# A change to a kernel

A Trainium2 kernel in Tile. Each change is traced through the code before it is run; then its result is given, and at the end why.

## The inputs

From the reference program:

~~~python
D_MODEL = 1024
BATCH = 1
SEQ = 1024
DEPTH = 1
CHUNK = 64
NORM_EPS = 1e-6
BRANCH_WIDTH = D_MODEL // 2
N_BRANCH = 3
GLA_HEADS = 4
GLA_DK = BRANCH_WIDTH // GLA_HEADS
GLA_DV = BRANCH_WIDTH // GLA_HEADS
GLA_RANK = 16
GLA_GATE_NORM = 16.0
S5_GROUP_CH = 16
S5_GROUPS = BRANCH_WIDTH // S5_GROUP_CH
S5_STATE = 64
S5_WIDTH = S5_GROUPS * S5_GROUP_CH
ML_HEADS = 4
ML_DH = BRANCH_WIDTH // ML_HEADS
ML_CONV = 4
D_FF = 2816
FFN_CONV = 3
GLA_QK = GLA_HEADS * GLA_DK
GLA_V = GLA_HEADS * GLA_DV
ML_W = ML_HEADS * ML_DH
IN_SPLITS = (GLA_QK, GLA_QK, GLA_V, GLA_RANK, GLA_V, S5_WIDTH,
             ML_W, ML_W, ML_W, ML_HEADS, ML_HEADS, ML_W, N_BRANCH * D_MODEL)
D_IN = sum(IN_SPLITS)
SPLIT_POINTS = tuple(int(v) for v in np.cumsum(IN_SPLITS)[:-1])
kernel_name = "hybrid_gla_s5_mlstm_convffn"
~~~

The reference program's inputs, by name, type and shape:

~~~text
x: float32 [1, 1024, 1024]
norm_mix_pre: float32 [1, 1024]
norm_mix_post: float32 [1, 1024]
norm_ffn_pre: float32 [1, 1024]
norm_ffn_post: float32 [1, 1024]
w_in: float32 [1, 1024, 7704]
gla_w_gk: float32 [1, 16, 512]
gla_b_gk: float32 [1, 512]
gla_norm: float32 [1, 128]
gla_w_proj: float32 [1, 512, 1024]
s5_a_re: float32 [1, 32, 64]
s5_a_im: float32 [1, 32, 64]
s5_log_dt: float32 [1, 32]
s5_b_re: float32 [1, 32, 64, 16]
s5_b_im: float32 [1, 32, 64, 16]
s5_c_re: float32 [1, 32, 16, 64]
s5_c_im: float32 [1, 32, 16, 64]
s5_d: float32 [1, 32, 16]
s5_w_glu: float32 [1, 512, 512]
s5_b_glu: float32 [1, 512]
s5_w_proj: float32 [1, 512, 1024]
ml_conv_w: float32 [1, 4, 1024]
ml_conv_b: float32 [1, 1024]
ml_b_i: float32 [1, 4]
ml_b_f: float32 [1, 4]
ml_w_proj: float32 [1, 512, 1024]
w_out: float32 [1, 1024, 1024]
ffn_w_up: float32 [1, 1024, 2816]
ffn_w_gate: float32 [1, 1024, 2816]
ffn_conv_w: float32 [1, 3, 2816]
ffn_conv_b: float32 [1, 2816]
ffn_w_down: float32 [1, 2816, 1024]
~~~

## The kernel

This version passes the check below. Parts that the changes do not touch are left out, as marked.

~~~python
import math
from contextlib import ExitStack
import concourse.bass as bass
import concourse.tile as tile
from concourse import mybir
from concourse._compat import with_exitstack
from concourse.masks import make_identity
F32 = mybir.dt.float32
F32R = mybir.dt.float32r
I32 = mybir.dt.int32
AF = mybir.ActivationFunctionType
ALU = mybir.AluOpType
AX = mybir.AxisListType
PSUM = bass.MemoryType.PSUM
DRAM = bass.MemoryType.DRAM
S = 1024
D = 1024
W = 512
RAW = 1
H = 4
DH = 128
DFF = 2816
NF = DFF // 128
EPS = 1e-6
C_Q, C_K, C_V, C_LR, C_R, C_SU = 0, 512, 1024, 1536, 1552, 2064
C_MQ, C_MK, C_MV, C_MI, C_MF, C_MO, C_G = 2576, 3088, 3600, 4112, 4116, 4120, 4632
@with_exitstack
def hybrid_layer(ctx: ExitStack, tc: tile.TileContext, a, out, dbg=None):
    nc = tc.nc
    pe, dve, act, pool, sync = nc.tensor, nc.vector, nc.scalar, nc.gpsimd, nc.sync
    const = ctx.enter_context(tc.tile_pool(name="const", bufs=1))
    wpool = ctx.enter_context(tc.tile_pool(name="w", bufs=2))
    small = ctx.enter_context(tc.tile_pool(name="small", bufs=4))
    ps2 = ctx.enter_context(tc.tile_pool(name="ps2", bufs=2, space=PSUM))
    ps1 = ctx.enter_context(tc.tile_pool(name="ps1", bufs=1, space=PSUM))
    dram = ctx.enter_context(tc.tile_pool(name="dram", bufs=1, space=DRAM))
    def big():
        return ps2.tile([128, 2, 512], F32, tag="z", name="z")
    def bank(shape):
        return ps1.tile(shape, F32, tag="m", name="m", bufs=3)
    def bank2(shape):
        return ps1.tile(shape, F32, tag="q", name="q", bufs=1)
    ident = const.tile([128, 128], F32, name="ident")
    make_identity(nc, ident)
    neghalf = const.tile([128, 8], F32, name="neghalf")
    pool.memset(neghalf, -0.5)
    pow_ins = []
    def rstd_of(ssq, n, width):
        r = small.tile([128, n], F32, tag="rstd", name="rstd")
        pool.tensor_scalar(r, ssq, 1.0 / width, EPS, op0=ALU.mult, op1=ALU.add)
        pow_ins.append(pool.tensor_tensor(r, r, neghalf[:, 0:n], op=ALU.pow))
        return r
    def after(first, then):
        tc.add_manual_dep(first.ins, then.ins.name,
                          mybir.DependencyInfo(mybir.DependencyClass.NoSync, mybir.DependencyReason.DATA),
                          reason="order")
    def split(hi, lo, src):
        act.copy(hi, src)
        dve.tensor_tensor(lo, src, hi.bitcast(F32), op=ALU.subtract)
    def load_w(srcs, rows, cols, step=0):
        raw = wpool.tile([128, rows, cols], F32, tag="raw", name="raw", bufs=RAW)
        hi = wpool.tile([128, rows, cols], F32R, tag="hi", name="hi")
        lo = wpool.tile([128, rows, cols], F32R, tag="lo", name="lo")
        for dst, src in srcs(raw):
            sync.dma_start(dst, src)
        for k in range(0, rows, step or rows):
            ks = slice(k, k + (step or rows))
            split(hi[:, ks, :], lo[:, ks, :], raw[:, ks, :])
        return hi, lo
    def col_tiles(w, cols):
        n = len(cols)
        return load_w(
            lambda raw: [
                (raw[:, :, i * 128:(i + 1) * 128],
                 w[:, c:c + 128].rearrange("(k p) c -> p k c", p=128))
                for i, c in enumerate(cols)
            ],
            w.shape[0] // 128, n * 128)
    def wide_tile(w, c0, n):
        return load_w(lambda raw: [(raw, w[:, c0:c0 + n].rearrange("(k p) c -> p k c", p=128))],
                      w.shape[0] // 128, n)
    def chan_major(wt, i, xh, xl, split_n=False):
        hi, lo = wt
        nk = hi.shape[1]
        ps = big()
        c = slice(i * 128, (i + 1) * 128)
        for ns in (((0,), (1,)) if split_n else ((0, 1),)):
            for k in range(nk):
                for p, (l, r) in enumerate(((hi, xh), (hi, xl), (lo, xh))):
                    for n in ns:
                        pe.matmul(ps[:, n, :], l[:, k, c], r(k, n),
                                  start=(k == 0 and p == 0), stop=(k == nk - 1 and p == 2))
        return ps
    def flat(ps):
        return ps.rearrange("p a b -> p (a b)")
    v_dram = [dram.tile([8, 128, W], F32, name=f"v{b}") for b in range(2)]
    su_dram = dram.tile([8, 128, W], F32, name="su")
    y_dram = [dram.tile([128, S], F32, name=f"y{j}") for j in range(4)]
    mg_dram = [dram.tile([128, S], F32, name=f"mg{j}") for j in range(8)]
    o_dram = [[dram.tile([128, S], F32, name=f"o{b}_{j}") for j in range(H)] for b in range(3)]
    x1_dram = [dram.tile([128, D], F32, name=f"x1_{i}") for i in range(8)]
    phase1 = ExitStack()
    up = phase1.enter_context(tc.tile_pool(name="u", bufs=1))
    uh = up.tile([128, 8, S], F32R, name="uh")
    ul = up.tile([128, 8, S], F32R, name="ul")
    evp = phase1.enter_context(tc.tile_pool(name="ev", bufs=2))
    s5p = phase1.enter_context(tc.tile_pool(name="s5", bufs=1))
    mc = phase1.enter_context(tc.tile_pool(name="mc", bufs=1))
    gp = phase1.enter_context(tc.tile_pool(name="g", bufs=14))
    def g(shape, dt=F32):
        return gp.tile(shape, dt, tag="g", name="g")
    def q4(shape):
        return s5p.tile(shape, F32, tag="q4", name="q4", bufs=9)
    def u_hi(k, n):
        return uh[:, k, n * 512:(n + 1) * 512]
    def u_lo(k, n):
        return ul[:, k, n * 512:(n + 1) * 512]
    w_in = a["w_in"][0]
    def transpose_split(src, hi_of, lo_of):
        for hf in range(2):
            ps = bank([128, 4, 128])
            for k in range(4):
                pe.transpose(ps[:, k, :], src[:, (hf * 4 + k) * 128:(hf * 4 + k + 1) * 128], ident)
            act.copy(hi_of(hf), ps)
            dve.tensor_tensor(lo_of(hf), ps, hi_of(hf).bitcast(F32), op=ALU.subtract)
    def tok_mm(wt, i, lhs, put, c0):
        hi, lo = wt
        ps = big()[:, 0, 0:hi.shape[2]]
        for k in range(8):
            for p, (l, r) in enumerate(((uh, hi), (ul, hi), (uh, lo))):
                pe.matmul(ps, lhs(l, k, i), r[:, k, :],
                          start=(k == 0 and p == 0), stop=(k == 7 and p == 2))
        put(i, c0, ps)
    def tok_lhs(l, k, i):
        return l[:, k, i * 128:(i + 1) * 128]
    def su_lhs(l, k, j):
        return l[:, k, j::8]
    def put_dram(dst):
        def put(i, c0, ps):
            n = min(ps.shape[1], W - c0)
            t = evp.tile([128, n], F32, tag="ev", name="ev")
            act.copy(t, ps[:, 0:n])
            sync.dma_start(dst[i, :, c0:c0 + n], t)
            if n < ps.shape[1]:
                act.copy(lif[:, i, :], ps[:, n:])
        return put
    lif = mc.tile([128, 8, 24], F32, name="lif")
    VN = 268
    def load_x(i):
        xt = g([128, D])
        for hf in range(2):
            c = slice(hf * 512, (hf + 1) * 512)
            sync.dma_start(xt[:, c], a["x"][0, i * 128:(i + 1) * 128, c])
        return xt
    ones = mc.tile([128, 128], F32, name="ones")
    pool.memset(ones, 1.0)
    grow = g([1, D])
    sync.dma_start(grow, a["norm_mix_pre"][0:1, :])
    xts = [load_x(0)]
    vw = [load_w(lambda raw: [(raw[:, k:k + 2, :],
                               w_in[k * 128:(k + 2) * 128, C_V:C_V + VN].rearrange("(k p) c -> p k c", p=128))
                              for k in range(0, 8, 2)], 8, VN, 2)]
    xts += [load_x(i) for i in range(1, 3)]
    gain = g([128, D])
    for hf in range(2):
        ps = bank([128, 512])
        pe.matmul(ps, ones[0:1, :], grow[:, hf * 512:(hf + 1) * 512], start=True, stop=True)
        act.copy(gain[:, hf * 512:(hf + 1) * 512], ps)
    for i in range(10):
        if i < 8:
            xt = xts[i]
            xn = g([128, D])
            ssq = small.tile([128, 1], F32, tag="ssq", name="ssq")
            act.activation(xn, xt, AF.Square, accum_out=ssq)
            r = rstd_of(ssq, 1, D)
            dve.scalar_tensor_tensor(out=xn, in0=xt, scalar=r[:, 0:1], in1=gain,
                                     op0=ALU.mult, op1=ALU.mult)
            t = slice(i * 128, (i + 1) * 128)
            transpose_split(xn, lambda hf: uh[:, hf * 4:hf * 4 + 4, t],
                            lambda hf: ul[:, hf * 4:hf * 4 + 4, t])
            if i + 3 < 8:
                xts.append(load_x(i + 3))
            if i == 0:
                vw.append(load_w(lambda raw: [
                    (raw[:, :, 0:260], w_in[:, C_V + VN:C_V + VN + 260].rearrange("(k p) c -> p k c", p=128)),
                    (raw[:, :, 260:268], w_in[:, C_MI:C_MI + 8].rearrange("(k p) c -> p k c", p=128))], 8, VN, 2))
            tok_mm(vw[0], i, tok_lhs, put_dram(v_dram[0]), 0)
        if i >= 2:
            tok_mm(vw[1], i - 2, tok_lhs, put_dram(v_dram[0]), VN)
    triu = mc.tile([128, 128], F32, name="triu")
    pool.affine_select(triu, ones, pattern=[[1, 128]], compare_op=ALU.is_ge, fill=0.0,
                       base=0, channel_multiplier=-1)
    sgn = mc.tile([128, 1], F32, name="sgn")
    pool.memset(sgn[0:64], 1.0)
    pool.memset(sgn[64:128], -1.0)
    sgnpi = mc.tile([128, 1], F32, name="sgnpi")
    twopi = 2.0 * math.pi * (1.0 - 2.0 ** -22)
    pool.memset(sgnpi[0:64], twopi)
    pool.memset(sgnpi[64:128], -twopi)
    rows = g([64, 128])
    pool.memset(rows, 0.0)
    sync.dma_start(rows[0:32], a["ml_conv_w"][0].rearrange("t (j p) -> (t j) p", p=128))
    sync.dma_start(rows[32:40], a["ml_conv_b"][0].rearrange("(j p) -> j p", p=128))
    sync.dma_start(rows[40:44], a["gla_b_gk"][0].rearrange("(j p) -> j p", p=128))
    sync.dma_start(rows[44:48], a["s5_b_glu"][0].rearrange("(j p) -> j p", p=128))
    sync.dma_start(rows[48:49], a["gla_norm"])
    ps = bank([128, 64])
    pe.transpose(ps, rows, ident[0:64, 0:64])
    cols = mc.tile([128, 64], F32, name="cols")
    dve.tensor_copy(cols, ps)
    ngk = mc.tile([128, 4], F32, name="ngk")
    dve.tensor_scalar(ngk, ps[:, 40:44], -1.0, None, op0=ALU.mult)
    half = mc.tile([128, 64], F32, name="half")
    dve.tensor_scalar(half, ps, 0.5, None, op0=ALU.mult)
    frow = g([88, 128])
    sync.dma_start(frow[0:66], a["ffn_conv_w"][0].rearrange("t (j p) -> (t j) p", p=128))
    sync.dma_start(frow[66:88], a["ffn_conv_b"][0].rearrange("(j p) -> j p", p=128))
    ps = bank([128, 88])
    pe.transpose(ps, frow, ident[0:88, 0:88])
    fcol = const.tile([128, 88], F32, name="fcol")
    dve.tensor_copy(fcol, ps)
    cmask = mc.tile([128, S], mybir.dt.bfloat16, name="cmask")
    pool.memset(cmask, 1.0)
    pool.memset(cmask.rearrange("p (c l) -> p c l", l=64)[:, :, 0:1], 0.0)
    pmask = g([128, 128])
    pool.tensor_copy(pmask, triu)
    pool.memset(pmask[0:64, 64:128], 0.0)
    imask = mc.tile([128, 1, 128], I32, name="imask")
    dve.tensor_copy(imask[:, 0, :], pmask)
    scz_t = g([128, 2, 4, 128])
    pool.memset(scz_t, 0.0)
    lrx = g([128, S], F32R)
    pool.memset(lrx.bitcast(F32), 0.0)
    for e in range(2):
        ps = bank([16, 4, 128])
        for q in range(4):
            pe.transpose(ps[:, q, :], lif[:, e * 4 + q, 0:16], ident)
        t = slice(e * 512, (e + 1) * 512)
        z = ps.rearrange("p a b -> p (a b)")
        act.copy(lrx[0:16, t], z)
        act.copy(lrx[64:80, t], z)
        dve.tensor_tensor(lrx[32:48, t], z, lrx[0:16, t].bitcast(F32), op=ALU.subtract)
    wgr = g([128, W])
    pool.memset(wgr, 0.0)
    for o in (0, 32, 64):
        sync.dma_start(wgr[o:o + 16, :], a["gla_w_gk"][0])
    wg = mc.tile([128, W], F32R, name="wg")
    wgl = g([128, W], F32R)
    split(wg, wgl, wgr)
    dve.tensor_copy(wg[64:96, :], wgl[64:96, :].bitcast(F32))
    def gla_gates(h):
        ps = big()
        for n in range(2):
            pe.matmul(ps[:, n, :], wg[:, h * 128:(h + 1) * 128], lrx[:, n * 512:(n + 1) * 512],
                      start=True, stop=True)
        z = flat(ps)
        bias = cols[:, 40 + h:41 + h]
        ax, mn, b = g([128, S]), g([128, S]), g([128, S])
        dve.tensor_scalar(mn, z, bias, 0.0, op0=ALU.add, op1=ALU.min)
        dve.scalar_tensor_tensor(out=ax, in0=mn, scalar=2.0, in1=z, op0=ALU.mult, op1=ALU.subtract)
        act.activation(ax, ax, AF.Exp, bias=ngk[:, h:h + 1])
        act.activation(ax, ax, AF.Ln, bias=1.0)
        dve.tensor_tensor(mn, mn, ax, op=ALU.subtract)
        dve.tensor_tensor_scan(b, cmask, mn, 0.0, op0=ALU.mult, op1=ALU.add)
        b3 = b.rearrange("p (c l) -> p c l", l=64)
        dve.tensor_tensor(mn.rearrange("p (c l) -> p c l", l=64),
                          b3[:, :, 63:64].to_broadcast([128, 16, 64]), b3, op=ALU.subtract)
        act.activation(ax, b, AF.Exp, scale=1.0 / 16)
        dec = small.tile([128, 16], F32, tag="dec", name="dec")
        act.copy(dec, ax[:, 63::64])
        act.activation(b, b, AF.Exp, scale=-1.0 / 16)
        act.activation(mn, mn, AF.Exp, scale=1.0 / 16)
        return ax, b, mn, dec
    def silu2(ps):
        t = g([128, S])
        act.activation(t, flat(ps), AF.Tanh, scale=0.5)
        dve.scalar_tensor_tensor(out=t, in0=t, scalar=1.0, in1=flat(ps), op0=ALU.add, op1=ALU.mult)
        return t
    def gla_inner(h, E, r2):
# ... lines 280 to 282 left out
        kt = g([128, 8, 128])
        for hf in range(2):
            ps = bank([128, 4, 128])
            for q in range(4):
                pr = hf * 4 + q
                pe.transpose(ps[:, q, :], kd[:, pr * 128:(pr + 1) * 128], ident)
            act.copy(kt[:, hf * 4:hf * 4 + 4, :], ps)
        for hf in range(2):
            ps = bank([128, 4, 128])
            for q in range(4):
                t = slice((hf * 4 + q) * 128, (hf * 4 + q + 1) * 128)
                pe.matmul(ps[:, q, :], ki[:, t], qd[:, t], start=True, stop=True)
            dve.copy_predicated(scz_t[:, hf], imask.to_broadcast([128, 4, 128]), ps)
        yield
        st = [g([128, 8, 128]) for _ in range(2)]
        pool.memset(st[0][:, 0, :], 0.0)
        for c in range(15):
# ... lines 300 to 302 left out
            pe.matmul(kv[:, c % 4, :], kt[p0:p0 + 64, pr, :], vt[p0:p0 + 64, pr, :],
                      start=True, stop=True)
            dve.scalar_tensor_tensor(
                out=st[(c + 1) // 8][:, (c + 1) % 8, :], in0=st[c // 8][:, c % 8, :],
                scalar=dec[:, c:c + 1], in1=kv[:, c % 4, :], op0=ALU.mult, op1=ALU.add)
        os_ = [g([128, 2, 4, 128]) for _ in range(2)]
        for hf in range(2):
            pa = bank([128, 4, 128])
            for q in range(4):
                pe.matmul(pa[:, q, :], scz_t[:, hf, q, :], vt[:, hf * 4 + q, :], start=True, stop=True)
            act.copy(os_[hf][:, 0], pa)
        yield
        yield
        for hf in range(2):
            oo, sq = os_[hf][:, 0], os_[hf][:, 1]
            pb = bank([128, 4, 128])
            for q in range(4):
                for e in range(2):
                    c = (hf * 4 + q) * 2 + e
                    pe.matmul(pb[e * 64:(e + 1) * 64, q, :], qd[:, c * 64:(c + 1) * 64],
                              st[c // 8][:, c % 8, :], start=True, stop=True)
            dve.tensor_tensor(oo, oo, pb, op=ALU.add)
            pool.tensor_tensor(sq, oo, oo, op=ALU.mult)
            ssq = small.tile([128, 4], F32, tag="ssq4", name="ssq4")
            dve.tensor_reduce(ssq, sq, axis=AX.X, op=ALU.add)
            rs = rstd_of(ssq, 4, DH)
            dve.tensor_tensor(oo, oo, rs.unsqueeze(2).to_broadcast([128, 4, 128]), op=ALU.mult)
        yield
        for hf in range(2):
            po = bank([128, 4, 128])
            for q in range(4):
                pe.transpose(po[:, q, :], os_[hf][:, 0, q, :], ident)
            t = slice(hf * 512, (hf + 1) * 512)
            dve.scalar_tensor_tensor(out=r2[0][:, t], in0=po.rearrange("p a b -> p (a b)"),
                                     scalar=half[:, 48:49], in1=r2[0][:, t], op0=ALU.mult, op1=ALU.mult)
        sync.dma_start(o_dram[0][h], r2[0])
    bi = mc.tile([128, 4], F32, name="bi")
    sync.dma_start(bi, a["ml_b_i"][0:1, :].broadcast_to([128, 4]))
    bf = mc.tile([128, 4], F32, name="bf")
    sync.dma_start(bf, a["ml_b_f"][0:1, :].broadcast_to([128, 4]))
    def mt(name, shape=(128, 4, 8)):
        return mc.tile(list(shape), F32, name=name)
    def f32c(t):
        return t.rearrange("p h j -> p (h j)")
    c_dram = dram.tile([32, 128], F32, name="c_dram")
    aa, s_in, enm, kwx, scx = mt("aa"), mt("s_in"), mt("enm"), mt("kwx"), mt("scx")
    kscale = 0.25 * DH ** -0.5
    def ml_gates():
        pack = g([128, 1032])
        free = [0]
        def mt(name, shape=(128, 4, 8)):
            n = math.prod(shape[1:])
            t = pack[0:shape[0], free[0]:free[0] + n]
            free[0] += n
            if len(shape) == 2:
                return t
            d = "abc"[:len(shape) - 1]
            return t.rearrange(f"p ({' '.join(d)}) -> p {' '.join(d)}", **{c: m for c, m in zip(d, shape[1:])})
        ig, xf, lf, e1 = mt("ig"), mt("xf"), mt("lf"), mt("e1")
        for dst, b_, o in ((ig, bi, 16), (xf, bf, 20)):
            dve.tensor_tensor(dst.rearrange("p h j -> p j h"), lif[:, :, o:o + 4],
                              b_.unsqueeze(1).to_broadcast([128, 8, 4]), op=ALU.add)
        dve.scalar_tensor_tensor(out=e1, in0=xf, scalar=-1.0, in1=xf, op0=ALU.mult, op1=ALU.max)
        act.activation(e1, e1, AF.Exp, scale=-1.0)
        act.activation(e1, e1, AF.Ln, bias=1.0)
        dve.tensor_scalar(lf, xf, 0.0, None, op0=ALU.min)
        dve.tensor_tensor(lf, lf, e1, op=ALU.subtract)
        yield
        ps = bank([128, 32])
        pe.matmul(ps, triu, f32c(lf), start=True, stop=True)
        bb = mt("bb")
        dve.tensor_copy(f32c(bb), ps)
        dve.tensor_tensor(aa, ig, bb, op=ALU.subtract)
        ps = bank([1, 32])
        pe.matmul(ps, ones[:, 0:1], f32c(lf), start=True, stop=True)
        blr = mt("blr", (1, 4, 8))
        dve.tensor_copy(f32c(blr), ps)
        yield
        ps = bank([32, 128])
        pe.transpose(ps, f32c(aa), ident)
        rowt = mt("rowt", (32, 3, 128))
        at, cm, ct = rowt[:, 0, :], rowt[:, 1, :], rowt[:, 2, :]
# ... lines 385 to 387 left out
        ps = bank([1, 32])
        pe.matmul(ps, cm[:, 127:128], ident[0:32, 0:32], start=True, stop=True)
        cmr = mt("cmr", (1, 4, 8))
        dve.tensor_copy(f32c(cmr), ps)
        d0 = mt("d0", (1, 4, 8))
        pool.memset(d0[:, :, 0:1], -3.0e38)
        dve.tensor_copy(d0[:, :, 1:8], blr[:, :, 0:7])
        dve.tensor_scalar(cmr[:, :, 0:1], cmr[:, :, 0:1], 0.0, None, op0=ALU.max)
        mcr = mt("mcr", (1, 2, 4, 8))
        dve.tensor_tensor_scan(f32c(mcr[:, 1]), f32c(d0), f32c(cmr), 0.0, op0=ALU.add, op1=ALU.max)
# ... lines 398 to 400 left out
        ps = bank([32, 1])
        pe.matmul(ps, f32c(mcr[:, 0]), ones[0:1, 0:1], start=True, stop=True)
        mcol = mt("mcol", (32, 1))
        dve.tensor_copy(mcol, ps)
        dve.tensor_scalar(ct, cm, mcol[:, 0:1], None, op0=ALU.max)
        sync.dma_start(c_dram, ct)
        ps = bank([128, 2, 32])
        pe.matmul(ps, ones[0:1, :], mcr.rearrange("p a h j -> p (a h j)"), start=True, stop=True)
        mb = mt("mb", (128, 2, 32))
        dve.tensor_copy(mb, ps)
        yield
        ps = bank([128, 32])
        pe.transpose(ps, ct, ident[0:32, 0:32])
        ctk = mt("ctk")
        dve.tensor_copy(f32c(ctk), ps)
        dve.tensor_tensor(f32c(s_in), mb[:, 0, :], f32c(ctk), op=ALU.subtract)
        act.activation(s_in, s_in, AF.Exp)
        dve.tensor_tensor(enm, bb, ctk, op=ALU.add)
        act.activation(enm, enm, AF.Exp, scale=-1.0)
        dve.tensor_tensor(f32c(kwx), f32c(aa), mb[:, 1, :], op=ALU.subtract)
        act.activation(kwx, kwx, AF.Exp)
        dve.tensor_scalar(kwx, kwx, kscale, None, op0=ALU.mult)
        dve.tensor_tensor(f32c(scx), mb[:, 0, :], mb[:, 1, :], op=ALU.subtract)
        act.activation(scx, scx, AF.Exp)
    def conv_silu2(ps, j):
        z = flat(ps)
        acc, t = g([128, S]), g([128, S])
        act.activation(acc, z, AF.Identity, scale=cols[:, 24 + j:25 + j], bias=cols[:, 32 + j:33 + j])
        for k in range(1, 4):
            dve.scalar_tensor_tensor(out=acc[:, k:], in0=z[:, 0:S - k],
                                     scalar=cols[:, (3 - k) * 8 + j:(3 - k) * 8 + j + 1],
                                     in1=acc[:, k:], op0=ALU.mult, op1=ALU.add)
        act.activation(t, acc, AF.Tanh, scale=0.5)
        dve.scalar_tensor_tensor(out=t, in0=t, scalar=1.0, in1=acc, op0=ALU.add, op1=ALU.mult)
        return t
    def ml_weights(h):
        wm = g([128, 8, 128])
        sync.dma_start(wm, c_dram[h * 8:(h + 1) * 8, :].unsqueeze(0).broadcast_to([128, 8, 128]))
        for j in range(8):
            act.activation(wm[:, j, :], wm[:, j, :], AF.Exp, scale=-1.0, bias=aa[:, h, j:j + 1])
        pool.affine_select(wm, wm, pattern=[[0, 8], [1, 128]], compare_op=ALU.is_ge, fill=0.0,
                           base=0, channel_multiplier=-1)
        return wm
    def ml_inner(h, wm, qm, km, tm):
# ... lines 445 to 455 left out
        for e in range(2):
            ps = bank([128, 4, 128])
            for q in range(4):
                t = slice((e * 4 + q) * 128, (e * 4 + q + 1) * 128)
                pe.matmul(ps[:, q, :], km[:, t], qm[:, t], start=True, stop=True)
            dve.scalar_tensor_tensor(out=wm[:, e * 4:e * 4 + 4, :], in0=ps, scalar=kscale,
                                     in1=wm[:, e * 4:e * 4 + 4, :], op0=ALU.mult, op1=ALU.mult)
# ... lines 463 to 465 left out
        for j in range(7):
            if j % 3 == 0:
                kv = bank([128, 3, 129])
            pe.matmul(kv[:, j % 3, :], kw[:, j, :], vx[:, j, :], start=True, stop=True)
            dve.scalar_tensor_tensor(out=st[:, j + 1, :], in0=st[:, j, :], scalar=scx[:, h, j:j + 1],
                                     in1=kv[:, j % 3, :], op0=ALU.mult, op1=ALU.add)
        yield
        nn = g([128, 8, 129])
        for j0, n in ((0, 3), (3, 3), (6, 2)):
            pa, pb = bank([128, 3, 129]), bank([128, 3, 129])
            for q in range(n):
                j = j0 + q
                pe.matmul(pb[:, q, :], qm[:, j * 128:(j + 1) * 128], st[:, j, :], start=True, stop=True)
                pe.matmul(pa[:, q, :], wm[:, j, :], vx[:, j, :], start=True, stop=True)
            dst = nn[:, j0:j0 + n, :]
            dve.tensor_tensor(dst, pb[:, 0:n, :],
                              s_in[:, h, j0:j0 + n].unsqueeze(2).to_broadcast([128, n, 129]), op=ALU.mult)
            dve.tensor_tensor(dst, dst, pa[:, 0:n, :], op=ALU.add)
        rd = small.tile([128, 8], F32, tag="rd", name="rd")
        dve.scalar_tensor_tensor(out=rd, in0=nn[:, :, 128], scalar=-1.0, in1=nn[:, :, 128],
                                 op0=ALU.mult, op1=ALU.max)
        dve.tensor_tensor(rd, rd, enm[:, h, :], op=ALU.max)
        dve.tensor_scalar(rd, rd, 2.0, None, op0=ALU.mult)
        dve.reciprocal(rd, rd)
        hd = g([128, 8, 128])
        dve.tensor_tensor(hd, nn[:, :, 0:128], rd.unsqueeze(2).to_broadcast([128, 8, 128]), op=ALU.mult)
        yield
        for e in range(2):
            po = bank([128, 4, 128])
            for q in range(4):
                pe.transpose(po[:, q, :], hd[:, e * 4 + q, :], ident)
            t = slice(e * 512, (e + 1) * 512)
            dve.scalar_tensor_tensor(out=tm[0][:, t], in0=tm[0][:, t], scalar=1.0,
                                     in1=po.rearrange("p a b -> p (a b)"), op0=ALU.add, op1=ALU.mult)
        sync.dma_start(o_dram[2][h], tm[0])
    def mul(o, x, y):
        pool.tensor_tensor(o, x, y, op=ALU.mult)
    def add(o, x, y):
        pool.tensor_tensor(o, x, y, op=ALU.add)
    def sub(o, x, y):
        pool.tensor_tensor(o, x, y, op=ALU.subtract)
    ptab = s5p.tile([128, 18, 32], F32, name="ptab")
    gtab = s5p.tile([128, 16, 32], F32, name="gtab")
    pr_t, pi_t = ptab[:, 0:9, :], ptab[:, 9:18, :]
    g_r, g_i = gtab[:, 0:8, :], gtab[:, 8:16, :]
    r8, t_hi, t_lo = (s5p.tile([128, 32], F32, name=n) for n in ("r8", "t_hi", "t_lo"))
    drow = s5p.tile([16, 32], F32, name="drow")
    iob = s5p.tile([128, 1, 128], F32, name="iob")
    magic = 1.5 * 2.0 ** 23
    def s5_base():
# ... lines 516 to 523 left out
        io = pool.iota(iob, pattern=[[0, 1], [1, 128]], base=0, channel_multiplier=0,
                  allow_small_or_imprecise_dtypes=True)
        after(last_a, io)
        ps = bank2([128, 2, 32])
        for i in range(2):
# ... lines 529 to 531 left out
        act.activation(ldt, ldt, AF.Exp)
        after(last_a, pool.tensor_tensor(mg, ldt, a_re, op=ALU.mult))
        act.activation(r8, mg, AF.Exp, scale=8.0)
        act.activation(mg, mg, AF.Exp)
# ... lines 536 to 539 left out
        dve.tensor_scalar(kk, th, 1.0 / (2.0 * math.pi), magic, op0=ALU.mult, op1=ALU.add)
        dve.tensor_scalar(kk, kk, -magic, None, op0=ALU.add)
        for c in (c1, c2, c3):
            dve.scalar_tensor_tensor(out=th, in0=kk, scalar=-c, in1=th, op0=ALU.mult, op1=ALU.add)
        dve.tensor_scalar(t1, th, 4.0 / math.pi, None, op0=ALU.mult)
        dve.tensor_scalar(kk, t1, magic, None, op0=ALU.add)
        dve.tensor_scalar(kk, kk, -magic, None, op0=ALU.add)
        sub(t1, t1, kk)
        fine = 1.5 * 2.0 ** 7
        dve.tensor_scalar(t_hi, t1, fine, None, op0=ALU.add)
        dve.tensor_scalar(t_hi, t_hi, -fine, None, op0=ALU.add)
        sub(t_lo, t1, t_hi)
        dve.tensor_scalar(th, th, 3.1415925, -3.1415925, op0=ALU.min, op1=ALU.max)
# ... lines 553 to 559 left out
        mul(pi_t[:, 1, :], mg, sn)
        dve.tensor_scalar(zr, pr_t[:, 1, :], -1.0, None, op0=ALU.add)
        mul(den, a_re, a_re)
        mul(t1, a_im, a_im)
# ... lines 564 to 574 left out
        def cmul(o_r, o_i, x_r, x_i, y_r, y_i, n):
            mul(o_r, x_r, y_r)
            mul(tp[:, 0:n, :], x_i, y_i)
            sub(o_r, o_r, tp[:, 0:n, :])
            mul(o_i, x_r, y_i)
            mul(tp[:, 0:n, :], x_i, y_r)
            add(o_i, o_i, tp[:, 0:n, :])
# ... lines 582 to 592 left out
    def s5_set(s):
        gs = slice(s * 4, s * 4 + 4)
        full = [128, 4, 8, 16]
        sq_ = [128, 4, 128]
        c0 = (s % 2) * 64
        def over_j(t):
            return t.unsqueeze(2).to_broadcast(full)
        def over_h(t):
            return t.rearrange("p n g -> p g n").unsqueeze(3).to_broadcast(full)
        bst = s5p.tile([128, 2, 4, 16], F32, tag="bst", name="bst", bufs=1)
        for i, nm, p0 in ((0, "s5_b_re", 0), (0, "s5_b_im", 64), (1, "s5_b_im", 0), (1, "s5_b_re", 64)):
            sync.dma_start(bst[p0:p0 + 64, i], a[nm][0, gs].rearrange("g p h -> p g h"))
        cl = s5p.tile([64, 3, 64], F32, tag="cl", name="cl", bufs=1)
# ... lines 606 to 615 left out
        ps = bank2([128, 2, 64])
        for i in range(2):
            pe.transpose(ps[:, i, :], cl[:, i:i + 2, :].rearrange("p a b -> p (a b)"), ident[0:64, 0:64])
        c01 = s5p.tile([128, 2, 4, 16], F32, tag="c01", name="c01", bufs=1)
        dve.tensor_scalar(c01[:, 0].rearrange("p g h -> p (g h)"), ps[:, 0, :], sgn[:, 0:1], None, op0=ALU.mult)
        dve.tensor_scalar(c01[:, 1].rearrange("p g h -> p (g h)"), ps[:, 1, :], -1.0, None, op0=ALU.mult)
        ca, tmp = q4(full), q4(full)
        pool.tensor_tensor(ca, over_j(c01[:, 0]), over_h(pr_t[:, 1:9, gs]), op=ALU.mult)
# ... lines 624 to 627 left out
        ps = bank2(sq_)
        for q in range(4):
            pe.transpose(ps[:, q, :], ba[:, q].rearrange("p j h -> p (j h)"), ident)
        act.copy(bv, ps)
        ps = bank2(sq_)
        for q in range(4):
            pe.transpose(ps[:, q, :], zr_[:, q].rearrange("p j h -> p (j h)"), ident)
        act.copy(ut, ps)
        kt = s5p.tile([16, 4, 15, 16], F32, tag="kt", name="kt", bufs=1)
        pool.memset(kt[:, :, 0:7, :], 0.0)
        ps = bank2([16, 4, 128])
        for q in range(4):
            pe.matmul(ps[:, q, 0:16], ba[:, q, 0, :], c01[:, 0, q, :], start=True, stop=True)
            pe.matmul(ps[:, q, 16:128], ba[:, q, 0, :],
                      ca[:, q, 0:7, :].rearrange("p n h -> p (n h)"), start=True, stop=True)
        act.copy(kt[:, :, 7:15, :], ps.rearrange("p q (n h) -> p q n h", h=16))
        dd = s5p.tile([16, 4, 16], F32, tag="dd", name="dd", bufs=1)
        pool.tensor_tensor(dd, ident[0:16, 0:16].unsqueeze(1).to_broadcast([16, 4, 16]),
# ... lines 646 to 653 left out
        for i in range(2):
            dve.tensor_scalar(pk, ph, magic, None, op0=ALU.add)
            dve.tensor_scalar(pk, pk, -magic, None, op0=ALU.add)
            sub(ph, ph, pk)
            if i == 0:
# ... lines 659 to 666 left out
        ps = bank2(sq_)
        for q in range(4):
            pe.matmul(ps[:, q, :], bv[:, q, :], ut[:, q, :], start=True, stop=True)
        act.copy(vv, ps)
        act.copy(ww[0:64], ps[64:128])
        act.copy(ww[64:128], ps[0:64])
        w1, w2, t1, xx = q4(sq_), q4(sq_), q4(sq_), q4([128, 4, 129])
        pool.memset(xx[:, :, 0:1], 0.0)
        def vtt(o, x, y, op):
            dve.tensor_tensor(o, x, y, op=op)
# ... lines 677 to 680 left out
        vtt(t1, vv, sn, ALU.mult)
        vtt(w2, w2, t1, ALU.subtract)
        for w, o in ((w1, vv), (w2, ww)):
            for q in range(4):
# ... lines 685 to 687 left out
        vtt(w1, vv, cs, ALU.mult)
        vtt(xx[:, :, 1:129], w1, t1, ALU.subtract)
        yield
        yield
        if s % 2 == 0:
            ysp.append(s5p.tile([128, 8, 128], F32, tag="ys", name="ys", bufs=1))
        ys = ysp[-1]
        dst = ys[:, :, c0:c0 + 64].rearrange("p j (g h) -> p g j h", h=16)
        ps = bank2(sq_)
        for q in range(4):
            pe.matmul(ps[:, q, :], ut[:, q, :], tt[:, q, :], start=True, stop=True)
        act.copy(dst, ps.rearrange("p q (j h) -> p q j h", h=16))
        ps = bank2(sq_)
        for q in range(4):
            pe.matmul(ps[:, q, :], xx[:, q, 0:128], ca[:, q].rearrange("p n h -> p (n h)"),
                      start=True, stop=True)
        dve.tensor_tensor(dst, dst, ps.rearrange("p q (j h) -> p q j h", h=16), op=ALU.add)
        if s % 2 == 0:
# ... lines 706 to 715 left out
    def s5_all():
        s5_base()
        yield
        for s in range(8):
            while s // 4 not in su_done:
                yield
            yield from s5_set(s)
            yield
    def glu():
        yh, yl = [], []
        for j in range(4):
            t, th_, tl = g([128, S]), g([128, S], F32R), g([128, S], F32R)
            sync.dma_start(t, y_dram[j])
            split(th_, tl, t)
            yh.append(th_)
            yl.append(tl)
        glu_w = wide_tile(a["s5_w_glu"][0], 0, 512)
        for j in range(4):
            ps = chan_major(glu_w, j, lambda k, n: yh[k][:, n * 512:(n + 1) * 512],
                            lambda k, n: yl[k][:, n * 512:(n + 1) * 512])
            t, y, o = g([128, S]), g([128, S]), g([128, S])
            sync.dma_start(y, y_dram[j])
# ... lines 738 to 743 left out
    def advance():
        for gen in list(running):
            try:
                next(gen)
            except StopIteration:
                running.remove(gen)
    def pump(n):
        for _ in range(n):
            advance()
    def su_half(hf, mid=None):
        wt = wide_tile(w_in, C_SU + hf * 256, 256)
        for i in range(8):
            tok_mm(wt, i, su_lhs, put_dram(su_dram), hf * 256)
            if i % 4 == 3:
                advance()
            if i == 1 and mid:
                mid()
        su_done.append(hf)
    su_done = []
    gates0 = []
    su_half(0, lambda: gates0.append(gla_gates(0)))
    E = gates0[0]
    running.append(ml_gates())
    running.append(s5_all())
    for h in range(H):
        wt = col_tiles(w_in, [C_K + h * 128, C_Q + h * 128])
        pk = flat(chan_major(wt, 0, u_hi, u_lo))
        advance()
# ... lines 772 to 775 left out
        dve.scalar_tensor_tensor(out=E[0], in0=pq, scalar=DH ** -0.5, in1=E[0], op0=ALU.mult, op1=ALU.mult)
        r2 = [None]
        running.append(gla_inner(h, E, r2))
        if h % 2 == 0:
            rw = col_tiles(w_in, [C_R + h * 128, C_R + (h + 1) * 128])
        E = gla_gates(h + 1) if h + 1 < H else None
        ps = chan_major(rw, h % 2, u_hi, u_lo)
        advance()
        r2[0] = silu2(ps)
    for hf in range(2):
        wt = wide_tile(w_in, C_MV + hf * 256, 256)
        for i in range(8):
            tok_mm(wt, i, tok_lhs, put_dram(v_dram[1]), hf * 256)
            if i % 4 == 3:
                advance()
    for h in range(H):
        wt = col_tiles(w_in, [C_MK + h * 128, C_MQ + h * 128])
        wm = ml_weights(h)
        ps = chan_major(wt, 0, u_hi, u_lo)
        advance()
        km = conv_silu2(ps, 4 + h)
        ps = chan_major(wt, 1, u_hi, u_lo)
        advance()
        qm = conv_silu2(ps, h)
        if h % 2 == 0:
            ow = col_tiles(w_in, [C_MO + h * 128, C_MO + (h + 1) * 128])
        ps = chan_major(ow, h % 2, u_hi, u_lo)
        advance()
        tm = g([128, S])
        act.activation(tm, flat(ps), AF.Tanh, scale=0.5)
        last = ml_inner(h, wm, qm, km, [tm])
        running.append(last)
    su_half(1)
    m_dram = dram.tile([8, 128, 7, 128], F32, name="m_dram")
    m7_dram = dram.tile([8, 128, 128], F32, name="m7_dram")
    pend = []
    def flush():
        while pend:
            pend.pop(0)()
    for bi_, b in enumerate((0, 2, 1)):
# ... lines 816 to 820 left out
        w_proj = a[("gla_w_proj", "s5_w_proj", "ml_w_proj")[b]][0]
        sc = 0.5 if b == 1 else 1.0
        oh, ol = [], []
        def load_o(b=b, sc=sc, oh=oh, ol=ol):
            for j in range(H):
                t, th_, tl = g([128, S]), g([128, S], F32R), g([128, S], F32R)
                sync.dma_start(t, o_dram[b][j])
                act.mul(th_, t, sc)
                dve.scalar_tensor_tensor(out=tl, in0=t, scalar=sc, in1=th_.bitcast(F32),
                                         op0=ALU.mult, op1=ALU.subtract)
                oh.append(th_)
                ol.append(tl)
        for jj in range(4):
            gw = wide_tile(w_in, C_G + b * D + jj * 256, 256)
            for e in range(2):
                j = jj * 2 + e
# ... lines 837 to 847 left out
                if e == 0:
                    pr = wpool.tile([128, 4, 256], F32, tag="raw", name="raw", bufs=RAW)
                    sync.dma_start(pr, w_proj[:, jj * 256:(jj + 1) * 256].rearrange("(k p) c -> p k c", p=128))
                    pw_ = (g([128, 4, 256], F32R), g([128, 4, 256], F32R))
                    split(pw_[0], pw_[1], pr)
                def ymm(j=j, e=e, t=t, pw_=pw_, oh=oh, ol=ol, bi_=bi_):
                    ps = chan_major(pw_, e, lambda k, n: oh[k][:, n * 512:(n + 1) * 512],
                                    lambda k, n: ol[k][:, n * 512:(n + 1) * 512])
                    advance()
                    dve.scalar_tensor_tensor(out=t, in0=t, scalar=1.0, in1=flat(ps), op0=ALU.add, op1=ALU.mult)
# ... lines 858 to 861 left out
                    if bi_ < 2:
                        sync.dma_start(mg_dram[j], t)
                    else:
                        md = m_dram[:, :, j, :] if j < 7 else m7_dram
                        sync.dma_start(md.rearrange("i p t -> p i t"),
                                       t.rearrange("p (i t) -> p i t", t=128))
                pend.append(ymm)
    flush()
    phase1.close()
    u2p = ctx.enter_context(tc.tile_pool(name="u2", bufs=1, reuse_waits="tile"))
    vh = u2p.tile([128, 8, S], F32R, name="vh")
    vl = u2p.tile([128, 8, S], F32R, name="vl")
    with tc.tile_pool(name="dt", bufs=2, reuse_waits="tile") as dt, tc.tile_pool(name="wo", bufs=1, reuse_waits="tile") as wop:
        gpost = wop.tile([128, D], F32, name="gpost")
        sync.dma_start(gpost, a["norm_mix_post"][0:1, :].broadcast_to([128, D]))
        gpre = wop.tile([128, D], F32, name="gpre")
        sync.dma_start(gpre, a["norm_ffn_pre"][0:1, :].broadcast_to([128, D]))
        wo = {}
        for nh in range(2):
            for kh in range(2):
                raw = wpool.tile([128, 4, 512], F32, tag="raw", name="raw", bufs=RAW)
                sync.dma_start(raw, a["w_out"][0, kh * 512:(kh + 1) * 512, nh * 512:(nh + 1) * 512]
                               .rearrange("(k p) c -> p k c", p=128))
                if nh == 0:
                    hi = wpool.tile([128, 4, 512], F32R, tag="hi", name="hi")
                    lo = wpool.tile([128, 4, 512], F32R, tag="lo", name="lo")
                else:
                    hi = wop.tile([128, 4, 512], F32R, name=f"woh{kh}")
                    lo = wop.tile([128, 4, 512], F32R, name=f"wol{kh}")
                for k in range(4):
                    split(hi[:, k, :], lo[:, k, :], raw[:, k, :])
                wo[nh, kh] = (hi, lo)
        for i in range(8):
            ts = slice(i * 128, (i + 1) * 128)
            mr = dt.tile([128, 8, 128], F32, tag="mr", name="mr")
            sync.dma_start(mr[:, 0:7, :], m_dram[i])
            sync.dma_start(mr[:, 7, :], m7_dram[i])
            mh = dt.tile([128, 8, 128], F32R, tag="mh", name="mh")
            ml = dt.tile([128, 8, 128], F32R, tag="ml", name="ml")
            for ks in (slice(0, 7), slice(7, 8)):
                act.mul(mh[:, ks, :], mr[:, ks, :], 0.5)
                dve.scalar_tensor_tensor(out=ml[:, ks, :], in0=mr[:, ks, :], scalar=0.5,
                                         in1=mh[:, ks, :].bitcast(F32), op0=ALU.mult, op1=ALU.subtract)
            ps = big()
            for nh in range(2):
                for k in range(8):
                    hi, lo = wo[nh, k // 4]
                    for p, (l, r) in enumerate(((mh, hi), (ml, hi), (mh, lo))):
                        pe.matmul(ps[:, nh, :], l[:, k, :], r[:, k % 4, :],
                                  start=(k == 0 and p == 0), stop=(k == 7 and p == 2))
            x1 = dt.tile([128, D], F32, tag="x1", name="x1")
            xr = dt.tile([128, D], F32, tag="xr", name="xr")
            sync.dma_start(xr, a["x"][0, ts, :])
            ssq = small.tile([128, 1], F32, tag="ssq", name="ssq")
            act.activation(x1, flat(ps), AF.Square, accum_out=ssq)
            r = rstd_of(ssq, 1, D)
            dve.scalar_tensor_tensor(out=x1, in0=flat(ps), scalar=r[:, 0:1], in1=gpost, op0=ALU.mult, op1=ALU.mult)
            dve.tensor_tensor(x1, x1, xr, op=ALU.add)
            sync.dma_start(x1_dram[i], x1)
            flush()
            def post(x1=x1, xr=xr, ts=ts):
                ssq = small.tile([128, 1], F32, tag="ssq", name="ssq")
                act.activation(xr, x1, AF.Square, accum_out=ssq)
                r = rstd_of(ssq, 1, D)
                dve.scalar_tensor_tensor(out=xr, in0=x1, scalar=r[:, 0:1], in1=gpre, op0=ALU.mult, op1=ALU.mult)
                transpose_split(xr, lambda hf: vh[:, hf * 4:hf * 4 + 4, ts],
                                lambda hf: vl[:, hf * 4:hf * 4 + 4, ts])
            pend.append(post)
        flush()
    def v_hi(k, n):
        return vh[:, k, n * 512:(n + 1) * 512]
    def v_lo(k, n):
        return vl[:, k, n * 512:(n + 1) * 512]
    acp = ctx.enter_context(tc.tile_pool(name="acc", bufs=1, reuse_waits="tile"))
    hp = ctx.enter_context(tc.tile_pool(name="h", bufs=4, reuse_waits="tile"))
    tp2 = ctx.enter_context(tc.tile_pool(name="ft", bufs=2, reuse_waits="tile"))
    acc = [acp.tile([128, D], F32, name=f"acc{i}") for i in range(8)]
    gfin = acp.tile([128, D], F32, name="gfin")
    sync.dma_start(gfin, a["norm_ffn_post"][0:1, :].broadcast_to([128, D]))
    w_up, w_gt, w_dn = a["ffn_w_up"][0], a["ffn_w_gate"][0], a["ffn_w_down"][0]
    def up_gate(f):
        fc = slice(f * 128, (f + 1) * 128)
        wt = load_w(lambda raw: [(raw[:, :, 0:128], w_up[:, fc].rearrange("(k p) c -> p k c", p=128)),
                                 (raw[:, :, 128:256], w_gt[:, fc].rearrange("(k p) c -> p k c", p=128))], 8, 256)
        z = flat(chan_major(wt, 0, v_hi, v_lo, split_n=(f == 0)))
        cv = tp2.tile([128, S], F32, tag="cv", name="cv")
# ... lines 948 to 954 left out
        hh = hp.tile([128, S], F32R, tag="hh", name="hh")
        hl = hp.tile([128, S], F32R, tag="hl", name="hl")
# ... lines 957 to 979 left out
    def finish(i):
        ssq = small.tile([128, 1], F32, tag="ssq", name="ssq")
        t = tp2.tile([128, D], F32, tag="cv", name="cv")
        act.activation(t, acc[i], AF.Square, accum_out=ssq)
        r = rstd_of(ssq, 1, D)
        x1 = tp2.tile([128, D], F32, tag="x1", name="x1")
        sync.dma_start(x1, x1_dram[i])
        for hf in range(2):
# ... lines 988 to 997 left out
_INS = ['x', 'norm_mix_pre', 'norm_mix_post', 'norm_ffn_pre', 'norm_ffn_post', 'w_in',
# ... lines 999 to 1003 left out
_OUTS = [((1, 1024, 1024), 'float32')]
def kernel(**inputs):
# ... lines 1006 to 1012 left out
    for name in _INS:
        a = _np.ascontiguousarray(inputs[name])
        arrays[f"in_{name}_dram"] = a
        args[name] = nc.dram_tensor(f"in_{name}_dram", a.shape, _mybir.dt.from_np(a.dtype), kind="ExternalInput").ap()
    outs = []
    for i, (shape, dtype) in enumerate(_OUTS):
        dt = _mybir.dt.from_np(_np.dtype(dtype))
        outs.append(nc.dram_tensor(f"out_{i}_dram", shape, dt, kind="ExternalOutput").ap())
# ... lines 1021 to 1025 left out
~~~

## The check

Each version is built for the chip and then run in the instruction-level simulator with its race detector on. The run must end, and the outputs must be finite and agree with the reference within bounds. A version can fail by a data race, a semaphore race, a deadlock, NaN or inf, wrong values, a read of memory that it has not written, or a refusal by the build. The simulator fills memory that was never written with NaN and refuses most reads of bytes that still belong to an earlier tile. Tile gives a tile its slot at its first write; tiles of one tag take their slots in the order in which the code first writes them, while other ready work may be reordered; a deadlock over slots is found when the kernel is built.

## Change 1, to the kernel above

~~~diff
--- before.py
+++ after.py
@@ -54,18 +54,27 @@
         tc.add_manual_dep(first.ins, then.ins.name,
                           mybir.DependencyInfo(mybir.DependencyClass.NoSync, mybir.DependencyReason.DATA),
                           reason="order")
+    chain = [False]
+    tail = {}
+    def ordered(eng, ins):
+        if chain[0]:
+            if eng in tail:
+                after(tail[eng], ins)
+            tail[eng] = ins
+        return ins
     def split(hi, lo, src):
-        act.copy(hi, src)
-        dve.tensor_tensor(lo, src, hi.bitcast(F32), op=ALU.subtract)
-    def load_w(srcs, rows, cols, step=0):
+        ordered("act", act.copy(hi, src))
+        ordered("dve", dve.tensor_tensor(lo, src, hi.bitcast(F32), op=ALU.subtract))
+    def load_w(srcs, rows, cols, late=None):
         raw = wpool.tile([128, rows, cols], F32, tag="raw", name="raw", bufs=RAW)
         hi = wpool.tile([128, rows, cols], F32R, tag="hi", name="hi")
         lo = wpool.tile([128, rows, cols], F32R, tag="lo", name="lo")
         for dst, src in srcs(raw):
             sync.dma_start(dst, src)
-        for k in range(0, rows, step or rows):
-            ks = slice(k, k + (step or rows))
-            split(hi[:, ks, :], lo[:, ks, :], raw[:, ks, :])
+        if late is None:
+            split(hi, lo, raw)
+        else:
+            late.append((hi, lo, raw))
         return hi, lo
     def col_tiles(w, cols):
         n = len(cols)
@@ -121,8 +130,7 @@
             ps = bank([128, 4, 128])
             for k in range(4):
                 pe.transpose(ps[:, k, :], src[:, (hf * 4 + k) * 128:(hf * 4 + k + 1) * 128], ident)
-            act.copy(hi_of(hf), ps)
-            dve.tensor_tensor(lo_of(hf), ps, hi_of(hf).bitcast(F32), op=ALU.subtract)
+            split(hi_of(hf), lo_of(hf), ps)
     def tok_mm(wt, i, lhs, put, c0):
         hi, lo = wt
         ps = big()[:, 0, 0:hi.shape[2]]
@@ -139,10 +147,10 @@
         def put(i, c0, ps):
             n = min(ps.shape[1], W - c0)
             t = evp.tile([128, n], F32, tag="ev", name="ev")
-            act.copy(t, ps[:, 0:n])
+            ordered("act", act.copy(t, ps[:, 0:n]))
             sync.dma_start(dst[i, :, c0:c0 + n], t)
             if n < ps.shape[1]:
-                act.copy(lif[:, i, :], ps[:, n:])
+                ordered("act", act.copy(lif[:, i, :], ps[:, n:]))
         return put
     lif = mc.tile([128, 8, 24], F32, name="lif")
     VN = 268
@@ -157,36 +165,53 @@
     grow = g([1, D])
     sync.dma_start(grow, a["norm_mix_pre"][0:1, :])
     xts = [load_x(0)]
+    late = []
     vw = [load_w(lambda raw: [(raw[:, k:k + 2, :],
                                w_in[k * 128:(k + 2) * 128, C_V:C_V + VN].rearrange("(k p) c -> p k c", p=128))
-                              for k in range(0, 8, 2)], 8, VN, 2)]
-    xts += [load_x(i) for i in range(1, 3)]
+                              for k in range(0, 8, 2)], 8, VN, late)]
+    xts += [load_x(i) for i in range(1, 4)]
+    vw.append(load_w(lambda raw: [
+        (raw[:, :, 0:260], w_in[:, C_V + VN:C_V + VN + 260].rearrange("(k p) c -> p k c", p=128)),
+        (raw[:, :, 260:268], w_in[:, C_MI:C_MI + 8].rearrange("(k p) c -> p k c", p=128))], 8, VN, late))
     gain = g([128, D])
     for hf in range(2):
         ps = bank([128, 512])
         pe.matmul(ps, ones[0:1, :], grow[:, hf * 512:(hf + 1) * 512], start=True, stop=True)
         act.copy(gain[:, hf * 512:(hf + 1) * 512], ps)
+    xns = []
+    def norm(i):
+        if i + 4 < 8:
+            xts.append(load_x(i + 4))
+        xn = g([128, D])
+        ssq = small.tile([128, 1], F32, tag="ssq", name="ssq")
+        ordered("act", act.activation(xn, xts[i], AF.Square, accum_out=ssq))
+        r = rstd_of(ssq, 1, D)
+        ordered("dve", dve.scalar_tensor_tensor(out=xn, in0=xts[i], scalar=r[:, 0:1], in1=gain,
+                                                op0=ALU.mult, op1=ALU.mult))
+        xns.append(xn)
+    def chunks(w, ks):
+        hi, lo, raw = w
+        for k in ks:
+            split(hi[:, k:k + 2, :], lo[:, k:k + 2, :], raw[:, k:k + 2, :])
+    chain[0] = True
+    norm(0)
+    chunks(late[0], (0,))
     for i in range(10):
         if i < 8:
-            xt = xts[i]
-            xn = g([128, D])
-            ssq = small.tile([128, 1], F32, tag="ssq", name="ssq")
-            act.activation(xn, xt, AF.Square, accum_out=ssq)
-            r = rstd_of(ssq, 1, D)
-            dve.scalar_tensor_tensor(out=xn, in0=xt, scalar=r[:, 0:1], in1=gain,
-                                     op0=ALU.mult, op1=ALU.mult)
             t = slice(i * 128, (i + 1) * 128)
-            transpose_split(xn, lambda hf: uh[:, hf * 4:hf * 4 + 4, t],
+            if i > 0 and i + 1 < 8:
+                norm(i + 1)
+            transpose_split(xns[i], lambda hf: uh[:, hf * 4:hf * 4 + 4, t],
                             lambda hf: ul[:, hf * 4:hf * 4 + 4, t])
-            if i + 3 < 8:
-                xts.append(load_x(i + 3))
             if i == 0:
-                vw.append(load_w(lambda raw: [
-                    (raw[:, :, 0:260], w_in[:, C_V + VN:C_V + VN + 260].rearrange("(k p) c -> p k c", p=128)),
-                    (raw[:, :, 260:268], w_in[:, C_MI:C_MI + 8].rearrange("(k p) c -> p k c", p=128))], 8, VN, 2))
+                chunks(late[0], (2, 4, 6))
+                norm(1)
+            if i in (1, 2):
+                chunks(late[1], (i * 4 - 4, i * 4 - 2))
             tok_mm(vw[0], i, tok_lhs, put_dram(v_dram[0]), 0)
         if i >= 2:
             tok_mm(vw[1], i - 2, tok_lhs, put_dram(v_dram[0]), VN)
+    chain[0] = False
     triu = mc.tile([128, 128], F32, name="triu")
     pool.affine_select(triu, ones, pattern=[[1, 128]], compare_op=ALU.is_ge, fill=0.0,
                        base=0, channel_multiplier=-1)
~~~

### Trace

1. Hunks in order.
- `chain`, `tail` and `ordered` are added. While `chain[0]` is set, each wrapped instruction gets a NoSync edge from the previous wrapped one of the same key.
- `split` wraps its two instructions. `load_w` swaps `step` for `late`, which either splits the whole tile at once or stores `(hi, lo, raw)`. Tags: raw (1 slot), hi and lo (2 slots each).
- `transpose_split` now calls `split` on a PSUM tile, tag m (3 banks).
- `put_dram` wraps its two ScalarE copies (ev, lif).
- The prologue loads x tiles 0..3 and both V weight tiles before `gain`. `norm(i)` and `chunks` are new. The loop is reordered and `chain[0]` is cleared after it.

2. `ordered` keys. Every call under "act" wraps an `act.` instruction and every call under "dve" a `dve.` one, so each edge joins two instructions of one queue, from earlier to later in the code. Could a NoSync edge stand in for a wait that is needed? Consecutive pairs on ScalarE: Square into xn0, copy into vw0 hi[0:2], copy into uh, copy into uh, copies into hi[2:4], [4:6], [6:8], Square into xn1, copy into ev. None reads its predecessor's output. On VectorE: xn0, lo[0:2], ul, ul, lo pieces, xn1. Again none reads its predecessor. The true dependencies (hi to lo, ssq to rstd to xn) cross engines and stay tracked by Tile. `after` takes `.ins` of what the builders return, the form already used for a GpSimd instruction. The edges replace no tracked dependency.

3. `load_w` callers. The two V loads pass `8, VN, late`; `late` is a list, so `late is None` is false and the tuple is appended. The other printed callers pass only rows and cols, so `split(hi, lo, raw)` runs over full [128, rows, cols] tiles. `hi.bitcast(F32)` on a whole tile is the form in `split(wg, wgl, wgr)`. Their old `step=0` gave one trip over all rows, so the effect is identical.

4. Are all rows of hi and lo written before the matmuls read them? vw[0]: `chunks(late[0], (0,))` covers rows 0:2, and `(2, 4, 6)` at i=0 covers 2:8, both traced before `tok_mm(vw[0], 0, ...)`. vw[1]: at i=1, `(i * 4 - 4, i * 4 - 2)` is (0, 2); at i=2 it is (4, 6). That covers 0:8, and the first `tok_mm(vw[1], 0)` comes at the end of i=2. The raw rows read by each piece are DMA destinations: four 2-row DMAs for raw0, and columns 0:260 with 260:268 for raw1. Every byte has a writer earlier in code order.

5. Index lists. xts holds 1 + 3 = 4 entries before `norm(0)`, which appends x tile 4. `norm(1)` appends 5, `norm(2)` 6, `norm(3)` 7, and `norm(4)` to `norm(7)` none. Calls: 0 before the loop, 1 at i=0, then `i > 0 and i + 1 < 8` gives 2..7 for i=1..6; at i=7 none. `xns[i]` exists at each `transpose_split`: at i=0 xns has one entry, at i=1 three, at i=7 eight. No tile is normalised twice or skipped.

6. The raw slot, the riskiest place. raw1's first DMA is written in code order before any reader of raw0, and the tag has one slot. Does this close a cycle? raw1 needs raw0's release, which needs the ScalarE and VectorE pieces of rows 0:8. By the chain those sit behind `norm(0)`, and those of rows 2:8 also behind both splits of transpose 0. Those need xt0, ssq, rstd, gain, grow, `ident` and m banks. None needs raw1. The first instruction that needs raw1 is `chunks(late[1], (0, 2))` at i=1, chained after the last reader of raw0. The data, slot and chain edges have no cycle.

7. Does the sync queue add one? In code order the x tile 4 DMA follows raw1's DMAs, and xn0 is first written after x tile 4 under tag g. If sync kept x tile 4 behind raw1, then xn0 would wait for x tile 4's slot, the vw0 pieces for xn0, and raw1 for the pieces: a cycle. The stated scheduling rule fixes first-write order only within a tag, while other ready work may be reordered. x tile 4 has a free slot (step 8) and tag g, while raw1 is not ready, so x tile 4 can be scheduled first on sync. Its DMA does not depend on raw1's completion. The cycle needs an order that the scheduler does not impose.

8. g slots, 14. First writes: grow, xt0..xt3, gain (6), xt4, xn0 (8), xt5, xn1 (10), xt6, xn2 (12), xt7, xn3 (14). xn4 is the fifteenth and needs a release. grow is last read by the two gain matmuls and xt0 by `norm(0)`, both free of xn4. Later ones, xn5 to xn7, take slots of earlier tiles, whose readers come earlier in the code. No wait points forward.

9. Chain against PSUM and ev slots. ScalarE at i=1: Square xn2, two uh copies, hi pieces of vw1, then the ev copy of token tile 1. The ev copy of tile 0 comes earlier, after Square xn1. It needs `tok_mm(vw[0], 0)`, which needs uh tile 0 and all vw0 pieces, all ahead of it in the chain. z has two slots and is first written in code order vw0:0, vw0:1, vw0:2, vw1:0, vw0:3; the releasing copies follow the same order. At i=8 and 9 only vw1 trips 6 and 7 remain. m tiles: two for gain, then two per transpose group, each released by its hi copy and lo subtract. ev has two slots and each is freed by its sync store. The orders agree.

10. hi and lo have two slots: vw0 and vw1 fill them. The third user is `su_half(0)`, which waits for the vw0 matmuls that finish at i=7. ssq and rstd have four slots; `norm` runs at most one token tile ahead.

11. Legality and collisions. `split` on PSUM has ScalarE read ps, then VectorE read ps with one PSUM input and one SBUF input. The subtract depends on hi, so the two reads of one bank are ordered. The Trainium skill's PSUM page allows both engines to read, and warns that two engines in one bank and quadrant at once collide; the hi dependency excludes that for this pair. GpSimd still touches only SBUF.

12. Values. The same hi copy and src minus hi subtraction run over the same row pairs, and the normalisation formula is unchanged. vw1's source columns are unchanged: 260 + 8, with 244 V columns and 24 going to lif. SBUF tags, sizes and slot counts do not grow.

13. Weighing. No race, unwritten read or value change follows from the printed lines. The riskiest new access is raw1's DMA into raw0's only slot. It is closed by raw0's release after `chunks(late[0], (2, 4, 6))` and by the freedom to place x tile 4's DMA ahead of it. What remains is the small chance that the builder meets the slot cycle of step 7. The forecast is a pass.

Verdict before the run: it passes the check (chance of passing: 80 in 100).

### Result

The version deadlocked.

~~~text
DeadlockException: Deadlock detected!
Tile kt_2122 (needed by I-2123, InstMemset from kernel.py::662) is waiting for a slot of tag 'kt' (without tag= or offset=, a tile's tag is its name) of pool 's5' (bufs=1); all of that tag's slots are held by kt_1474.
Tile raw_155 (needed by I-158, InstDMACopy from kernel.py::73) is waiting for a slot of tag 'raw' (without tag= or offset=, a tile's tag is its name) of pool 'w' (bufs=1); all of that tag's slots are held by raw_139.
Tile dd_2134 (needed by I-2135, InstTensorTensor from kernel.py::670) is waiting for a slot of tag 'dd' (without tag= or offset=, a tile's tag is its name) of pool 's5' (bufs=1); all of that tag's slots are held by dd_1486.
Tile bst_1964 (needed by I-1965, InstDMACopy from kernel.py::629) is waiting for a slot of tag 'bst' (without tag= or offset=, a tile's tag is its name) of pool 's5' (bufs=1); all of that tag's slots are held by bst_1352.
Tile cl_2769 (needed by I-2770, InstDMACopy from kernel.py::632) is waiting for a slot of tag 'cl' (without tag= or offset=, a tile's tag is its name) of pool 's5' (bufs=1); all of that tag's slots are held by cl_1969.
If the tiles on a line above must be live at the same time, raise bufs= for their tag or give some of them another tag.
  line 1046, in kernel: with _tile.TileContext(nc) as tc:
~~~

## Trying a fix

The decisive line says `raw_155`, the second V weight tile, waits for the one `raw` slot, which `raw_139`, the first, still holds. `raw_139` is freed only by the six splits of rows 2:8 and the two of rows 0:2, all wrapped by `ordered`. From earlier to later these edges close no loop. `add_manual_dep(from_inst, to_inst.name, ...)` most likely makes its first argument wait for its second, but `after` passes `first.ins` first. The Square of `xn` 0 then waits for the copy of rows 0:2, that copy for the `uh` copy, and the `uh` copy, through the transposes, for `xn` 0. The `s5` lines are likely only followers. The new `after(tail[eng], ins)` set this off. Each edge must run from the later instruction to the earlier; mending `after` also turns both `last_a` calls.

~~~diff
--- before.py
+++ after.py
@@ -52,5 +52,5 @@
         return r
     def after(first, then):
-        tc.add_manual_dep(first.ins, then.ins.name,
+        tc.add_manual_dep(then.ins, first.ins.name,
                           mybir.DependencyInfo(mybir.DependencyClass.NoSync, mybir.DependencyReason.DATA),
                           reason="order")
~~~

With the arguments exchanged, each chained instruction waits only for one traced before it, so the Square of token tile 0 can start, the eight pieces run and the `raw` slot is released. No tile size, slot count or value changes. The direction is inferred from the deadlock. The two `last_a` edges turn as well, and the definition of `last_a` is not printed; it must come earlier than its uses, so a loop there is unlikely. Chance of passing: 77 in 100.

The patched version passed the check.

The run confirms that exchanging the two arguments is enough, with the second V load left early and the chain kept; the patched version was not run on a chip. The patch cures the fault and gives up nothing of the change. The two `last_a` edges turned with it, untested alone, on a guess about a left-out definition. "the six splits of rows 2:8" is false: `chunks(late[0], (2, 4, 6))` makes three splits, six instructions, and rows 0:2 take one.

## Why change 1 failed

The rule is the direction of `add_manual_dep`: the first argument waits for the instruction named second. It comes from the pass after the exchange alone, and agrees with `issue_after`, which adds its edge to `ins` from each instruction that its block traces on `ins`'s engine. The kernel before the change already had this `after`, but its printed uses are only the two `last_a` ones in `s5_base`; no `ordered` chain joined the edge with the path from Square through transpose to copy.

On a chip. The build stops while the instructions are being ordered, so no program exists and nothing reaches a chip.

The trace in hindsight. Step 2 went wrong. It says each edge joins two instructions "from earlier to later in the code" and checks `.ins`, queue membership and that no instruction reads its predecessor's output. The direction of `tc.add_manual_dep(first.ins, then.ins.name, ...)` was assumed to be the one that the names `first` and `then` suggest. Step 1 already reads the edges of `ordered` in that way. Nothing tested which argument waits, and the earlier use with `last_a` proved only that such a call builds.

Reversing one edge on paper would have shown the stake.

Steps 6, 8 and 9 inherit the error: "The data, slot and chain edges have no cycle", "No wait points forward" and "The orders agree" hold only for forward edges. The patched version, which has those edges, passed with raw1's load still early, so the cycle through sync that step 7 weighed does not arise there. Step 13's forecast falls with step 2. The slot count in step 8 recounts correctly to 14 at `xn3`.

To carry over. When a change starts to chain many instructions through an existing manual-dependency helper, establish which argument waits, then follow one edge together with a data path such as Square, transpose, copy. A helper that built with a few isolated edges does not show that its direction is right.
